# A change to a kernel

A Trainium2 kernel in raw Bass. Each change is traced through the code before it is run; then its result is given, and at the end why.

## The inputs

From the reference program:

~~~python
D_MODEL = 1024
BATCH = 1
SEQ = 1024
DEPTH = 1
DEC_BATCH = 8
DEC_SEQ = 1
PAST_LEN = 8192
PAGE_SIZE = 128
CONV_W = D_MODEL // 2
CONV_K = 3
GLA_HEADS = 4
GLA_V = D_MODEL // 2
GLA_K = GLA_V // 2
GLA_DK = GLA_K // GLA_HEADS
GLA_DV = GLA_V // GLA_HEADS
GLA_RANK = 16
GLA_TAU = 16.0
GLA_CHUNK = 64
MIX_W = CONV_W + GLA_V
IN_COLS = 3 * CONV_W + 2 * GLA_K + 2 * GLA_V + GLA_RANK
IN_SPLITS = (CONV_W, 2 * CONV_W, 3 * CONV_W, 3 * CONV_W + GLA_K, 3 * CONV_W + 2 * GLA_K,
             3 * CONV_W + 2 * GLA_K + GLA_V, 3 * CONV_W + 2 * GLA_K + 2 * GLA_V)
N_MEM = 256
MEM_HEADS = 4
MEM_DH = D_MODEL // MEM_HEADS
N_GROUPS = 4
EXP_PER_GROUP = 4
N_EXPERTS = N_GROUPS * EXP_PER_GROUP
TOP_K_INNER = 2
EXPERT_FF = 256
EPS = 1e-6
kernel_name = "hymba_conv_gla_hiermoe_step"
~~~

The reference program's inputs, by name, type and shape:

~~~text
x_prompt: float32 [1, 1024, 1024]
x_sample: float32 [8, 1, 1024]
state_conv: float32 [1, 8, 2, 512]
state_gla: float32 [1, 8, 4, 64, 128]
cache_mem_k: float32 [1, 8, 256, 4, 256]
cache_mem_v: float32 [1, 8, 256, 4, 256]
mem_prompt: float32 [1, 256, 1024]
norm_mix: float32 [1, 1024]
w_in: float32 [1, 1024, 3088]
conv_w: float32 [1, 3, 512]
gla_gate_up: float32 [1, 16, 256]
gla_gate_b: float32 [1, 256]
gla_out_norm: float32 [1, 512]
w_out: float32 [1, 1024, 1024]
norm_mem: float32 [1, 1024]
w_q: float32 [1, 1024, 1024]
w_k: float32 [1, 1024, 1024]
w_v: float32 [1, 1024, 1024]
w_o: float32 [1, 1024, 1024]
norm_ffn: float32 [1, 1024]
router_group: float32 [1, 1024, 4]
router_group_b: float32 [1, 4]
router_expert: float32 [1, 4, 1024, 4]
router_expert_b: float32 [1, 4, 4]
w_gate: float32 [1, 16, 1024, 256]
w_up: float32 [1, 16, 1024, 256]
w_down: float32 [1, 16, 256, 1024]
norm_final: float32 [1024]
~~~

## The kernel

This version passes the check below. Parts that the changes do not touch are left out, as marked.

~~~python
from contextlib import ExitStack
import concourse.bass as bass
from concourse import mybir
F32 = mybir.dt.float32
F32R = mybir.dt.float32r
BF16 = mybir.dt.bfloat16
I32 = mybir.dt.int32
U32 = mybir.dt.uint32
ALU = mybir.AluOpType
ACT = mybir.ActivationFunctionType
AX = mybir.AxisListType
P = 128
def build(nc, x_prompt, x_sample, state_conv, state_gla, cache_mem_k, cache_mem_v, mem_prompt,
# ... lines 14 to 17 left out
    D = x_prompt.shape[2]
    KB = D // P
    SEQ = x_prompt.shape[1]
    DB = x_sample.shape[0]
    NT = SEQ // P
    TILES = NT + 1
    COLS = SEQ + DB
# ... lines 25 to 29 left out
    QB = HEADS * DK // P
# ... lines 31 to 33 left out
    MEM = mem_prompt.shape[1]
    MB = MEM // P
    MH, DH = 4, D // 4
    NG, EG = 4, 4
    NE = NG * EG
    FF = w_gate.shape[3]
    EPS = 1e-6
    STEPS = 2 * COLS // P + NE
    NSLOT = STEPS * P
    LEAST = COLS // P
    PAD = 1 << 14
    WR = 3
    rows = [P] * NT + [DB]
# ... lines 47 to 51 left out
    def add(kind, i, w, c0, n=P):
# ... lines 53 to 140 left out
    with ctx:
        def sb(name, shape, dt=F32):
            return ctx.enter_context(nc.sbuf_tensor(name, shape, dt))
# ... lines 144 to 147 left out
        def dram(name, shape, dt=F32):
            return nc.dram_tensor(name, shape, dt, kind="Internal").ap()
        d_mkT = dram("d_mkT", [P, KB * MEM])
        d_x1 = dram("d_x1", [COLS, D])
# ... lines 152 to 158 stand in the diff
        w_lo = sb("w_lo", [P, 2, KB, P], F32R)
        RAW = 3
        sizes = dict(feat=KB * COLS, vtm=TILES * VB * P, qk=2 * QB * COLS, zb=QB * COLS, tmp=4 * (COLS + 2),
                     qe=QB * SEQ, raw=RAW * KB * P, S=4 * QB * DV)
        base, tot = {}, 0
# ... lines 164 to 166 left out
        arena = sb("arena", [P, tot])
        def region(k, off=0, n=None, parts=P):
            n = sizes[k] - off if n is None else n
            assert off + n <= sizes[k], (k, off, n)
            return arena[0:parts, base[k] + off:base[k] + off + n]
        ident = sb("ident", [P, P])
        ones = sb("ones", [P, P])
# ... lines 174 to 182 left out
        stT = sb("stT", [P, CB, 2 * DB])
        epsb = sb("epsb", [P, 1])
# ... lines 185 to 191 stand in the diff
        adec = sb("adec", [P, QB, DB])
        L = sb("L", [P, TILES, 20])
        raw = region("raw").rearrange("p (s k n) -> p s k n", s=RAW, k=KB)
        feat = region("feat").rearrange("p (k n) -> p k n", k=KB)
        vtm = region("vtm").rearrange("p (t n) -> p t n", t=TILES)
# ... lines 197 to 200 left out
        S = region("S").rearrange("p (s k v) -> p s k v", s=4, k=QB)
        gain = region("qe", 0, D)
        TW = COLS + 2
        tmp = [region("tmp", i * TW, TW) for i in range(4)]
        xb = [region("tmp", i * TW, D) for i in range(2)]
        hb = [region("tmp", (2 + i) * TW, D) for i in range(2)]
        lrT = region("qk", 3 * COLS, COLS, 16)
        TW = COLS + 2
# ... lines 209 to 211 left out
        sel_a = region("qe", D, DB * P, DB).rearrange("q (b p) -> q b p", b=DB)
        qs = region("S", 0, D, DB)
        cache = [region("tmp", i * MB * D, MB * D).rearrange("p (m d) -> p m d", m=MB) for i in range(2)]
# ... lines 215 to 220 stand in the diff
        grt = region("tmp", 3 * TW + HEADS * P, HEADS * P)
        kdt = [region("tmp", i * QB * P, QB * P) for i in range(2)]
        pT = region("qk", 0, MH * MB * HT).rearrange("p (e n) -> p e n", e=MH * MB)
        pr = [region("zb", i * MH * MEM, MH * MEM).rearrange("p (h m) -> p h m", h=MH) for i in range(2)]
        h3T = [region("zb", i * D, D).rearrange("p (k n) -> p k n", k=KB) for i in range(2)]
        G = [pb("G0", [P, 3, 512]), pb("G1", [P, 3, 512])]
        T = pb("T", [P, 2, 512])
# ... lines 228 to 245 stand in the diff
        x_in = [s["x_in0"], s["x_in1"]]
        N_CONST = 0
        x_out = [s["x_out0"], s["x_out1"]]
        h_out = [s["h_out0"], s["h_out1"]]
        def wait_x_out(eng, j):
            eng.wait_ge(x_out[j % 2], 16 * len([i for i in range(TILES, j + 1) if i % 2 == j % 2]))
        def wait_h_out(eng, j):
            eng.wait_ge(h_out[j % 2], 16 * len([i for i in range(2 * TILES, j + 1) if i % 2 == j % 2]))
# ... lines 254 to 262 left out
            def link(ins):
                count[0] += 1
                ins.then_inc(sm, 1)
                eng.wait_ge(sm, count[0])
# ... lines 267 to 272 left out
        yrows = [y_prompt[0, t * P:(t + 1) * P, :] for t in range(NT)] + [y_sample[:, 0, :]]
        def drows(d, t):
            return d[t * P:t * P + rows[t], :]
# ... lines 276 to 296 left out
        def take(n):
            nonlocal_o[0] += n
            return arena[:, nonlocal_o[0] - n:nonlocal_o[0]]
# ... lines 300 to 318 left out
        ohg, oh1, oh2 = (t3(take(TILES * NG), TILES) for _ in range(3))
        esel, e2, ww, ee = (t3(take(TILES * EG), TILES) for _ in range(4))
        cj = take(NG)
# ... lines 322 to 329 stand in the diff
        tci = sb("tci", [P, NE], I32)
        tab_off = sb("tab_off", [P, STEPS], I32)
        tab_need = sb("tab_need", [P, STEPS], I32)
# ... lines 333 to 339 stand in the diff
        cst = sb("cst", [P, TILES, 4])
        GU = [G[0][:, 0, :], G[1][:, 0, :]]
# ... lines 342 to 351 stand in the diff
        def sp_moe(sp):
            def load_expert(e):
                wv = arena[:, (e % WR) * WSZ:(e % WR + 1) * WSZ]
                gu = wv[:, 0:KB * 2 * FF].rearrange("p (k a f) -> p k a f", k=KB, a=2)
                sp.dma_start(gu[:, :, 0, :], w_gate[0, e].rearrange("(k p) f -> p k f", p=P)).then_inc(wt_in[e % WR], 16)
                sp.dma_start(gu[:, :, 1, :], w_up[0, e].rearrange("(k p) f -> p k f", p=P)).then_inc(wt_in[e % WR], 16)
                sp.dma_start(wv[:, KB * 2 * FF:].rearrange("p (k d) -> p k d", k=FF // P),
                             w_down[0, e].rearrange("(k p) d -> p k d", p=P)).then_inc(wt_in[e % WR], 16)
# ... lines 360 to 373 stand in the diff
                if e + 1 < NE:
                    arrived(e + 1)
                if e + WR < NE:
# ... lines 377 to 380 left out
            rows_out = sp.value_load(tab_last[0:1, 1:2], min_val=16 * LEAST, max_val=8 * STEPS)
            sp.wait_ge(s["moe_done"], steps_done)
            sp.wait_ge(s["y_out0"], rows_out)
# ... lines 384 to 414 stand in the diff
            pool.wait_ge(s["xg_z"], 1)
            def gather(t):
                if t >= 2:
                    pool.wait_ge(s["tx_done"], t - 1)
                pool.indirect_dma_start(out=xg[t % 2], out_offset=None, in_=d_h3,
                                        in_offset=bass.IndirectOffsetOnAxis(ap=tidx[:, t:t + 1].bitcast(U32), axis=0),
                                        bounds_check=COLS - 1, oob_is_err=False).then_inc(s[f"xg_in{t % 2}"], 16)
            def scatter(t):
                pool.wait_ge(s["y_rdy"], t + 1)
                pool.indirect_dma_start(out=d_y, out_offset=bass.IndirectOffsetOnAxis(ap=ridx[:, t:t + 1].bitcast(U32), axis=0),
                                        in_=yb[t % 2], in_offset=None, bounds_check=2 * COLS - 1,
                                        oob_is_err=False).then_inc(s[f"y_out{t % 2}"], 16)
# ... lines 427 to 442 left out
        def pe_moe(pe):
# ... lines 444 to 451 stand in the diff
                pe.wait_ge(s[f"xg_in{b}"], n_in)
# ... lines 453 to 507 left out
        def act_moe(act):
# ... lines 509 to 512 left out
            def rows_in(b, n):
                act.wait_ge(s["tx_done"], n)
                act.copy(hT[b], XT[:, :, :].rearrange("p a (k n) -> p (a k) n", n=P)).then_inc(s["hT_rdy"], 1)
            def gate(b, n):
                act.wait_ge(s["gu_done"], n)
                act.activation(sg[b], GU[b][:, 0:FF], ACT.Silu).then_inc(s["sg_done"], 1)
            def hidden(b, n):
                act.wait_ge(s["ht_done"], n)
                act.copy(hidT[b], HTp).then_inc(s["hidT_rdy"], 1)
            rows_in(0, 1)
            act.wait_ge(s["r_tab"], 1)
# ... lines 524 to 535 left out
            gate(1, last)
            hidden(1, last)
# ... lines 538 to 546 stand in the diff
            link = links["dve"]
            v = nc.vector
# ... lines 549 to 555 stand in the diff
            link(v.memset(valid, 1.0))
            link(v.memset(valid[:, NT:TILES], 0.0))
            link(v.memset(valid[0:DB, NT:TILES], 1.0))
            link(v.memset(tmask, 1.0))
# ... lines 560 to 565 stand in the diff
            def first_max(vals, mx, oh):
                link(v.reduce_max(mx, vals, AX.X))
                link(v.tensor_tensor(oh, vals, bc(mx.unsqueeze(2), [P, TILES, NG]), ALU.is_equal))
# ... lines 569 to 572 left out
            v.tensor_tensor(ee, gl, bc(gmx.unsqueeze(2), [P, TILES, NG]), ALU.subtract).then_inc(s["r_ge"], 1)
# ... lines 574 to 580 left out
            v.tensor_tensor(dlt, m2, m1, ALU.subtract).then_inc(s["r_d"], 1)
# ... lines 582 to 586 left out
            v.tensor_tensor(M, OH1, OH2, ALU.add).then_inc(s["r_M"], 1)
            dve.wait_ge(s["r_gexp"], 1)
            link(v.reduce_sum(gsm, ee, AX.X))
            dve.wait_ge(s["r_dexp"], 1)
# ... lines 591 to 594 left out
            dve.wait_ge(s["r_rank"], 1)
# ... lines 596 to 605 left out
            link(v.tensor_tensor(slotA, T[:, 0, 0:NTE].rearrange("p (t e) -> p t e", t=TILES),
                                 incE.rearrange("p (e t) -> p t e", t=TILES), ALU.add))
            link(v.tensor_tensor(slotA, slotA, bc(tbase.unsqueeze(1), [P, TILES, NE]), ALU.add))
# ... lines 609 to 618 stand in the diff
            link(v.tensor_scalar(tab_need[:, :], est, 1.0, None, ALU.add))
            link(v.tensor_copy(em3, est))
            for j in range(WR, NE, WR):
# ... lines 622 to 625 left out
            link(v.tensor_single_scalar(tab_pairs[:, :], tab_pairs[:, :], 1, ALU.logical_shift_right))
            link(v.tensor_scalar(tab_last[:, 0:1], tab_pairs[:, :], 2.0, 1.0, ALU.mult, ALU.add))
            link(v.tensor_scalar(tab_last[:, 1:2], tab_pairs[:, :], 16.0, None, ALU.mult))
# ... lines 629 to 638 stand in the diff
            def product(b, n, used):
                dve.wait_ge(s["sg_done"], n)
                if used is not None:
                    dve.wait_ge(s["ht_done"], used)
                v.tensor_tensor(hid[b], GU[b][:, FF:2 * FF], sg[b], ALU.mult).then_inc(s["hid_done"], 1)
# ... lines 644 to 659 left out
                        out_rows(1 - b, t + 1, 16 * it)
            last = 2 * pairs
# ... lines 662 to 680 stand in the diff
            link_raw = [0]
            def load_block(n):
                w, c0, width = blocks[n]
                if n >= RAW:
                    sp.wait_ge(s["split_done"], n - RAW + 1)
# ... lines 686 to 717 left out
            for what, i in order:
# ... lines 719 to 762 left out
                elif what == "sq":
# ... lines 764 to 766 left out
                    sp.dma_start(region("vtm", 0, KB * MEM), d_mkT).then_inc(s["mk_in"], 16)
# ... lines 768 to 773 left out
                    for b in range(DB):
                        if b >= 2:
                            sp.wait_ge(s["q_sc"], 2 * b - 2)
                        sp.dma_start(cache[b % 2], cache_mem_k[0, b].rearrange("(m p) h d -> p m (h d)", p=P)).then_inc(s[f"kc_in{b % 2}"], 16)
                    for b in range(DB):
                        sp.wait_ge(s["q_sc"], 2 * DB - (2 if b == 0 else 0))
                        if b >= 2:
                            sp.wait_ge(s["q_o"], b - 1)
                        sp.dma_start(cache[b % 2], cache_mem_v[0, b].rearrange("(m p) h d -> p m (h d)", p=P)).then_inc(s[f"vc_in{b % 2}"], 16)
                elif what == "pv" and i == 1:
# ... lines 784 to 786 left out
                    sp.dma_start(gain, norm_ffn[0].partition_broadcast(P)).then_inc(s["gain_in"], 16)
                    load_x(norm_seq[2 * TILES])
                    load_x(norm_seq[2 * TILES + 1])
            sp_moe(sp)
# ... lines 791 to 798 stand in the diff
        @block.gpsimd
        def _(pool):
            link = chain(pool, s["g_ch"])
# ... lines 802 to 808 stand in the diff
                                    pattern=[[1, P]], channel_multiplier=-1))
            link(pool.affine_select(out=cmask[:, :], in_=cmask[:, :], compare_op=ALU.is_ge, fill=0.0, base=0,
                                    pattern=[[1, P]], channel_multiplier=-1))
# ... lines 812 to 814 left out
            pool.memset(L[:, :, :], 0.0).then_inc(s["masks_rdy"], 1)
            pool_moe(pool)
        @block.tensor
        def _(pe):
# ... lines 819 to 822 left out
            def stream(n, part=(0, KB)):
                kind, b = kinds[n]
                u, slot, width = use(n), n % 2, blocks[n][2]
                if part[0] == 0:
                    pe.wait_ge(s["split_done"], n + 1)
# ... lines 828 to 864 left out
            for what, i in order:
# ... lines 866 to 924 left out
                elif what == "gate":
                    wait_read(pe, at[("lr", 0)])
                    pe.wait_ge(s["const_in"], N_CONST)
                    for b in range(QB):
# ... lines 929 to 933 left out
                        ins.then_inc(s["big_done"], 1)
# ... lines 935 to 949 left out
                elif what == "ga":
                    t = i
# ... lines 952 to 958 stand in the diff
                    for q in range(2):
                        for k in range(QB):
                            ins = pe.matmul(T[:, q, k * P:(k + 1) * P], kT[q * DK:(q + 1) * DK, k, c0:c0 + P],
# ... lines 962 to 1010 left out
                elif what == "gso":
# ... lines 1012 to 1017 left out
                    ins.then_inc(s["gs_o"], 1)
                elif what == "gsm":
                    pe.wait_ge(s["gs_sq"], 1)
                    pe.wait_ge(s["a_rt"], NT)
                    pe.matmul(X[:, 0, 0:HEADS * DB], ones[:, :], gsq[:, 0:HEADS * DB], start=True,
                              stop=True).then_inc(s["gs_ms"], 1)
# ... lines 1024 to 1029 left out
                elif what == "smax":
                    pe.wait_ge(s["q_sc"], 2 * DB)
                    pe.wait_ge(s["s_e"], NT // 2)
# ... lines 1033 to 1035 left out
                elif what == "sprob":
                    pe.wait_ge(s["q_pn"], 1)
                    for m in range(MB):
                        ins = pe.transpose(back[:, 1, m * DB * MH:(m + 1) * DB * MH], sps[:, m * P:(m + 1) * P],
                                           ident[0:DB * MH, 0:DB * MH])
# ... lines 1041 to 1047 stand in the diff
                            if b >= 1:
                                pe.wait_ge(s["q_sc"], 2 * b - 1 + c)
                            pe.matmul(G[c][:, 0, :], sel_a[:, b, :], qs[:, c * 512:(c + 1) * 512], start=True,
                                      stop=True).then_inc(s["q_bc"], 1)
                    def values(b):
# ... lines 1053 to 1063 stand in the diff
                    def scores(t):
                        if t == 0:
                            pe.wait_ge(s["mk_in"], 16)
                        if t >= 2:
                            pe.wait_ge(s["s_e"], t - 1)
# ... lines 1069 to 1105 left out
        def _(act):
# ... lines 1107 to 1163 left out
            def square(i):
# ... lines 1165 to 1176 left out
                act.activation(hb[j % 2][0:r, :], xb[j % 2][0:r, :], ACT.Square,
                               accum_out=ssum[0:r, j, 0:1]).then_inc(s["sq_done"], 1)
# ... lines 1179 to 1206 left out
            for what, i in order:
# ... lines 1208 to 1242 left out
                elif what == "prep":
# ... lines 1244 to 1259 left out
                    act.activation(tmp[1][:, 0:SEQ], tmp[1][:, 0:SEQ], ACT.Exp, scale=-inv).then_inc(s["p_e"], 1)
                elif what == "vT":
                    act.wait_ge(s["v_tr"], i + 1)
                    act.copy(vtm[:, 0:NT, i * P:(i + 1) * P], T[:, :, :].rearrange("p a (t n) -> p (a t) n", n=P)).then_inc(s["vt_ev"], 1)
                    if i == VB - 1:
                        act.wait_ge(s["v_tr"], VB + 1)
                        act.copy(vtm[0:DB, NT, :], T[0:DB, 0, :]).then_inc(s["vt_ev"], 1)
                elif what == "gk":
# ... lines 1268 to 1270 left out
                    act.copy(kdt[i % 2][:, :], X[:, 0, 0:QB * P]).then_inc(s["a_kdt"], 1)
                elif what == "go":
# ... lines 1273 to 1275 left out
                    act.activation(gsq.rearrange("p (q n) -> p q n", q=2), T[:, :, 0:QB * P], ACT.Square).then_inc(s["a_sq"], 1)
# ... lines 1277 to 1280 left out
                    act.activation(grt, X[:, 0, :], ACT.Sqrt, scale=1.0 / DV, bias=epsb[:, 0:1]).then_inc(s["a_rt"], 1)
                elif what == "gso":
# ... lines 1283 to 1289 stand in the diff
                    act.wait_ge(s["gs_ms"], 1)
                    act.wait_ge(s["a_norm"], NT)
                    act.activation(grt[:, 0:n], X[:, 0, 0:n], ACT.Sqrt, scale=1.0 / DV, bias=epsb[:, 0:1]).then_inc(s["gs_rt"], 1)
                elif what == "ysplit":
                    act.wait_ge(s["big_done"], use(at[("g", VB - 1)]) + 1)
                    wait_read(act, at[("cb", CB - 1)])
                    for k in range(KB):
                        if k == CB:
                            act.wait_ge(s["g_used"], VB)
                            act.wait_ge(s["yg_done"], 1)
                        act.copy(act_hi[:, k, :], feat[:, (k + CB) % KB, :]).then_inc(s["ys_hi"], 1)
                elif what == "sq":
                    act.wait_ge(s["q_tr"], 1)
                    act.wait_ge(s["gs_out"], 16 * 2 * QB)
                    act.copy(qs.rearrange("p (a n) -> p a n", a=2), back[0:DB]).then_inc(s["q_ev"], 1)
                elif what == "smax":
                    act.wait_ge(s["q_mx"], 1)
                    act.activation(sps[:, :], back[0:DB * MH, 0, 0:MEM], ACT.Exp, scale=DH ** -0.5, bias=sst[:, 1:2],
# ... lines 1308 to 1317 stand in the diff
                        if t >= 2:
                            act.wait_ge(s["s_tr"], t - 1)
                        pair = (T[:, :, :], back)[t % 2]
                        for h in range(MH):
                            ins = act.activation(pr[t % 2][:, h, :], pair[:, h // 2, (h % 2) * MEM:(h % 2 + 1) * MEM], ACT.Exp,
                                                 scale=DH ** -0.5, bias=smx[:, t % 2, 1, h:h + 1],
                                                 accum_out=smx[:, t % 2, 2, h:h + 1])
                        ins.then_inc(s["s_e"], 1)
# ... lines 1326 to 1333 left out
                    act.copy(pT[:, :, c0:c0 + P], G[0][:, 1:3, :].rearrange("p a (e n) -> p (a e) n", n=P)).then_inc(s["s_pT"], 1)
                elif what == "pv":
                    for k in range(KB):
                        act.wait_ge(s["s_pv"], i * KB + k + 1)
                        act.copy(act_hi[:, k, i * HT:(i + 1) * HT], G[k % 2][:, 0, :]).then_inc(s["s_pvhi"], 1)
            act_moe(act)
        @block.vector
        def _(dve):
# ... lines 1342 to 1348 left out
            def read_out(n):
# ... lines 1350 to 1372 left out
                elif kind == "cb":
                    y = chunks(feat[:, VB + b, :])
                    dve.wait_ge(s["big_done"], u + 1)
                    dve.wait_ge(s["u_used"], b + 1)
                    v.tensor_tensor(y, G[grp[u]][:, :, 0:CH], y, ALU.mult).then_inc(free[grp[u]], 1)
                elif kind == "g":
                    wait_read(dve, n)
                    if b == 0:
                        dve.wait_ge(s["a_norm"], NT)
# ... lines 1382 to 1384 left out
            def evac_lo(f, col0, r):
                dve.wait_ge(s["nhi_done"], f + 1)
                v.tensor_tensor(act_lo[:, :, col0:col0 + r], fwd[f % 2].rearrange("p a (k n) -> p (a k) n", n=P)[:, :, 0:r],
                                act_hi[:, :, col0:col0 + r], ALU.subtract).then_inc(s["nlo_done"], 1)
# ... lines 1389 to 1392 left out
            def residual(i):
# ... lines 1394 to 1396 left out
                r = rows[t]
# ... lines 1398 to 1404 stand in the diff
                same = [x for x in norm_seq if x // TILES == stage]
                p = same.index(i)
                def mean_square(x):
                    jx, rx = nseq[x], rows[x % TILES]
                    dve.wait_ge(s["sq_done"], jx + 1)
                    v.tensor_scalar(ssum[0:rx, jx, 1:2], ssum[0:rx, jx, 0:1], 1.0 / D, EPS, ALU.mult, ALU.add).then_inc(s["ms_done"], 1)
# ... lines 1411 to 1429 left out
            for what, i in order:
# ... lines 1431 to 1505 left out
                elif what == "us":
                    dve.wait_ge(s["a_ds"], NT)
                    v.tensor_copy(sel_g, bcast(ident[0:DB, 0:DB].unsqueeze(2), [DB, DB, P])).then_inc(s["gs_a"], 1)
                elif what == "gsb":
                    for b in (i, i + 1):
                        dve.wait_ge(s["gs_bc"], b + 1)
# ... lines 1512 to 1518 left out
                        ins.then_inc(s["gs_kv"], 1)
                    if i == DB - 2:
                        dve.wait_ge(s["gs_kv"], DB)
                        dve.wait_ge(s["gs_in"], 16 * QB)
# ... lines 1523 to 1528 left out
                        ins.then_inc(s["gs_sn"], 1)
                elif what == "gsm":
                    dve.wait_ge(s["gs_rt"], 1)
# ... lines 1532 to 1538 stand in the diff
                    for h in range(VB):
                        ins = v.scalar_tensor_tensor(feat[:, h, SEQ:COLS], feat[:, h, SEQ:COLS], glag[:, h:h + 1], gsil[:, h, :],
# ... lines 1541 to 1543 left out
                    ins.then_inc(s["yg_done"], 1)
                    for k in range(KB):
                        dve.wait_ge(s["ys_hi"], k + 1)
                        v.tensor_tensor(act_lo[:, k, :], feat[:, (k + CB) % KB, :], act_hi[:, k, :], ALU.subtract).then_inc(s["ys_lo"], 1)
# ... lines 1548 to 1553 stand in the diff
                    dve.wait_ge(s["q_ex"], 1)
                    link(v.reciprocal(sst[:, 3:4], sst[:, 2:3]))
# ... lines 1556 to 1563 stand in the diff
                            dve.wait_ge(s["q_sc"], 2 * b)
                        dve.wait_ge(s[f"kc_in{b % 2}"], 16 * (b // 2 + 1))
                        for c in range(2):
                            dve.wait_ge(s["q_bc"], 2 * b + c + 1)
                            if c == 1:
                                dve.wait_ge(s["q_sc"], 2 * b + 1)
                            for m in range(MB):
                                for j in range(2):
                                    h = 2 * c + j
                                    ins = v.tensor_tensor_reduce(out=kprod, in0=cache[b % 2][:, m, h * DH:(h + 1) * DH],
                                                                 in1=G[c][:, 0, j * DH:(j + 1) * DH], scale=1.0, scalar=0.0,
                                                                 op0=ALU.mult, op1=ALU.add,
                                                                 accum_out=ksc[:, m, b * MH + h:b * MH + h + 1])
                                    if not (m == MB - 1 and j == 1):
                                        link(ins)
                            ins.then_inc(s["q_sc"], 1)
                    def maxima(t):
# ... lines 1581 to 1583 left out
                        v.tensor_scalar(smx[:, t % 2, 1, :], smx[:, t % 2, 0, :], -(DH ** -0.5), None, ALU.mult).then_inc(s["s_mx"], 1)
# ... lines 1585 to 1621 left out
~~~

## The check

Each version is built for the chip and then run in the instruction-level simulator with its race detector on. The run must end, and the outputs must be finite and agree with the reference within bounds. A version can fail by a data race, a semaphore race, a deadlock, NaN or inf, wrong values, a read of memory that it has not written, or a refusal by the build. The simulator fills memory that was never written with NaN and refuses most reads of bytes that still belong to an earlier tile. The race detector takes semaphore waits and drains, with what follows from them, as order. Queue order serves between TensorE's matmuls and transposes, except in the row-tile case below; on another engine it does not order a compute instruction's write after an earlier compute instruction's read, whatever the distance. It also counts as data races, when nothing orders them, two engines on one PSUM bank and 32-partition quadrant, reads included; two matmuls from different row tiles of one tiling mode into one bank and quadrant; and two Pool instructions in which different Q7 cores both read or both write the same 16 partitions, the cores being counted from each operand's start partition. A wait on an engine's compute instruction covers its earlier compute instructions. Most reads of SBUF or PSUM bytes last written under another tensor's name are refused, padding included.

## Change 1, to the kernel above

~~~diff
--- before.py
+++ after.py
@@ -152,7 +152,6 @@
         d_x2 = dram("d_x2", [COLS, D])
         d_h3 = dram("d_h3", [COLS, D])
         d_y = dram("d_y", [2 * COLS, D])
-        d_list = dram("d_list", [NSLOT, 1], I32)
         act_hi = sb("act_hi", [P, KB, COLS], F32R)
         act_lo = sb("act_lo", [P, KB, COLS], F32R)
         w_hi = sb("w_hi", [P, 2, KB, P], F32R)
@@ -185,7 +184,6 @@
         sst = sb("sst", [DB * MH, 4])
         smx = sb("smx", [P, 2, 4, MH])
         ksc = sb("ksc", [P, MB, DB * MH])
-        pTs = sb("pTs", [P, MB, DB * MH])
         sps = sb("sps", [DB * MH, MEM])
         ssum = sb("ssum", [P, 3 * TILES + TILES, 4])
         dec = sb("dec", [P, QB, NCK])
@@ -215,6 +213,8 @@
         mkT = region("vtm", 0, KB * MEM).rearrange("p (k m) -> p k m", k=KB)
         mv_sb = region("vtm", KB * MEM, MB * D).rearrange("p (m d) -> p m d", m=MB)
         kprod = region("vtm", KB * MEM + MB * D, DH)
+        pTz = region("vtm", KB * MEM + MB * D, MB * DB * DB * MH).rearrange("p (m b e) -> p m b e", m=MB, b=DB)
+        so = region("S", 0, D, DB * MH)
         HT = SEQ // 2
         Am = [region("tmp", 2 * TW + i * HEADS * P, HEADS * P).rearrange("p (q k n) -> p q k n", q=2, k=QB) for i in range(2)]
         gsq = region("tmp", 3 * TW, HEADS * P)
@@ -228,18 +228,20 @@
         lower4 = T[:, :, 0:QB * P].rearrange("p q (k n) -> p q k n", k=QB)
         fwd = [T[:, :, :], G[0][:, 1:3, :]]
         back = G[1][:, 1:3, :]
-        names = """const_in ident_rdy ones_rdy masks_rdy raw_in0 raw_in1 raw_in2 hi_done split_done big_done free0 free1
+        def own_head(h):
+            return T[:, 0, 0:KB * DB * MH].rearrange("p (k b e) -> p k b e", k=KB, e=MH)[:, 2 * h:2 * h + 2, :, h]
+        names = """const_in ident_rdy masks_rdy raw_in0 raw_in1 raw_in2 hi_done split_done big_done free0 free1
         x_in0 x_in1 gain_in h_done sq_done ms_done rt_done fwd_done nhi_done nlo_done x_out0 x_out1 h_out0 h_out1 back_done res_done
         mem_in mk_spill mem_tm_tr mem_tm_ev mem_out
         st_in st_tr st_ev u_used g_used us_tr us_ev cs_out z_abs z_ln la_done
         p_d1 p_d2 p_e p_m p_x prep_done v_tr vt_ev
         a_mm a_kd a_cp a_kdt a_ds a_S a_o a_sq a_ms a_rt a_norm
-        gs_in gs_bc gs_kv gs_a gs_sn gs_o gs_oev gs_sq gs_ms gs_rt gs_out yg_done ys_hi ys_lo
+        gs_in gs_bc gs_kv gs_a gs_sn gs_o gs_sq gs_ms gs_rt so_ev so_tr gs_out yg_done ys_hi ys_lo
         mk_in mv_in s_mm s_mx s_e s_p s_tr s_pT s_pv s_pvhi s_pvlo
         kc_in0 kc_in1 vc_in0 vc_in1 q_tr q_ev q_bc q_sc q_t2 q_mx q_ex q_pn q_t3 q_pT q_o q_ohi q_olo
-        r_mm r_L r_ge r_gexp r_d r_dexp r_M r_rank r_slot r_tab iota_rdy l_init l_st l_sc l_in l_f l_tr l_ids
+        r_mm r_L r_ge r_gexp r_d r_dexp r_M r_rank r_slot r_tab iota_rdy l_tr l_ids
         wt_in0 wt_in1 wt_in2 wt_rdy moe_done xg_in0 xg_in1 tx_done hT_rdy gu_done sg_done hid_done ht_done hidT_rdy y_rdy y_out0 y_out1 xg_z
-        c_gain c_in0 c_in1 c_y c_sq c_ms c_rt c_h c_out0 c_out1 a_ch d_ch g_ch""".split()
+        c_gain c_in0 c_in1 c_in2 c_in3 c_y c_sq c_ms c_rt c_h c_out0 c_out1 c_out2 a_ch d_ch g_ch""".split()
         s = {n: sem(n) for n in names}
         raw_in = [s["raw_in0"], s["raw_in1"], s["raw_in2"]]
         free = [s["free0"], s["free1"]]
@@ -322,8 +324,15 @@
         valid, gmx, wmx, gsm, m1, m2, dlt, wt1, wt2, slf = (take(TILES) for _ in range(10))
         tcnt, tend, tbase, one16 = (take(NE) for _ in range(4))
         stepf, est, em3, ec = (take(STEPS) for _ in range(4))
-        lf = take(P)
+        posf = take(P)
+        entry = take(2 * TILES).rearrange("p (c t) -> p c t", c=2)
+        slotpf, slotsf = take(2 * TILES), take(2 * TILES)
         assert nonlocal_o[0] <= tot, (nonlocal_o, tot)
+        n = 2 * TILES
+        at_pos = arena[:, o + 2 * D:o + 2 * D + n * P].rearrange("p (i n) -> p i n", i=n)
+        at_step = arena[:, o + 2 * D + n * P:o + 2 * D + n * (P + STEPS)].rearrange("p (i n) -> p i n", i=n)
+        assert n * (P + STEPS) <= 4 * D + 6 * FF
+        slotp = sb("slotp", [P, 2, TILES], I32)
         slot = sb("slot", [P, 2, TILES], I32)
         rid = sb("rid", [P, TILES, 2], I32)
         stepi = sb("stepi", [P, STEPS], I32)
@@ -333,7 +342,7 @@
         tab_end = sb("tab_end", [P, NE], I32)
         tab_last = sb("tab_last", [P, 2], I32)
         tab_pairs = sb("tab_pairs", [P, 1], I32)
-        lrow = sb("lrow", [STEPS, P], I32)
+        posi = sb("posi", [P, P], I32)
         ridx = sb("ridx", [P, STEPS], I32)
         tidx = sb("tidx", [P, STEPS], I32)
         wcol = sb("wcol", [P, 2, TILES])
@@ -342,10 +351,10 @@
         XT = T
         HTp = G[0][:, 1, 0:FF].rearrange("p (k n) -> p k n", k=FF // P)
         Y = G[1][:, 1:3, :]
-        cy = [arena[:, i * 2 * D:(i + 1) * 2 * D].rearrange("p (r d) -> p r d", r=2) for i in range(2)]
-        cx = [arena[:, (4 + i) * D:(5 + i) * D] for i in range(2)]
-        cg = arena[:, 6 * D:7 * D]
-        co = [arena[:, (7 + i) * D:(8 + i) * D] for i in range(2)]
+        cy = [arena[:, i * 2 * D:(i + 1) * 2 * D].rearrange("p (r d) -> p r d", r=2) for i in range(4)]
+        co = [arena[:, (8 + i) * D:(9 + i) * D] for i in range(3)]
+        cx = [arena[:, (11 + i) * D:(12 + i) * D] for i in range(4)]
+        cg = arena[:, 15 * D:16 * D]
         wt_in = [s["wt_in0"], s["wt_in1"], s["wt_in2"]]
         def step_pairs(eng):
             return eng.value_load(tab_pairs[0:1, 0:1], min_val=0, max_val=STEPS // 2 - LEAST) + LEAST
@@ -360,14 +369,12 @@
             def arrived(e):
                 sp.wait_ge(wt_in[e % WR], 48 * (e // WR + 1))
                 sp.sem_inc(s["wt_rdy"], 1)
-            sp.wait_ge(s["l_st"], 1)
-            sp.dma_start(d_list.rearrange("(a b) o -> a (b o)", a=STEPS), lrow[:, :]).then_inc(s["l_init"], 16)
             sp.wait_ge(s["r_mm"], TILES)
             sp.wait_ge(s["r_L"], TILES)
             for e in range(WR):
+                if e == WR - 1:
+                    sp.wait_ge(s["l_ids"], 1)
                 load_expert(e)
-            sp.wait_ge(s["l_sc"], 16 * 2 * TILES)
-            sp.dma_start(lrow[:, :], d_list.rearrange("(a b) o -> a (b o)", a=STEPS)).then_inc(s["l_in"], 16)
             sp.wait_ge(s["r_tab"], 1)
             arrived(0)
             for e in range(NE):
@@ -384,31 +391,26 @@
             sp.wait_ge(s["y_out1"], rows_out)
             for t in (3 * TILES - 1, 3 * TILES - 2):
                 wait_x_out(sp, t)
-            sp.dma_start(cg, norm_final.partition_broadcast(P)).then_inc(s["c_gain"], 16)
             for t in range(TILES + 2):
+                if t == 1:
+                    sp.dma_start(cg, norm_final.partition_broadcast(P)).then_inc(s["c_gain"], 16)
                 if t < TILES:
                     r = rows[t]
-                    if t >= 2:
-                        sp.wait_ge(s["c_h"], t - 1)
-                    sp.dma_start(cy[t % 2][0:r], d_y[2 * t * P:2 * (t * P + r), :].rearrange("(p r) d -> p r d", r=2)).then_inc(s[f"c_in{t % 2}"], 16)
-                    sp.dma_start(cx[t % 2][0:r, :], drows(d_x2, t)).then_inc(s[f"c_in{t % 2}"], 16)
+                    if t >= 4:
+                        sp.wait_ge(s["c_sq"], t - 3)
+                        sp.wait_ge(s["c_h"], t - 3)
+                    sp.dma_start(cx[t % 4][0:r, :], drows(d_x2, t)).then_inc(s[f"c_in{t % 4}"], 16)
+                    sp.dma_start(cy[t % 4][0:r], d_y[2 * t * P:2 * (t * P + r), :].rearrange("(p r) d -> p r d", r=2)).then_inc(s[f"c_in{t % 4}"], 16)
                 if t >= 2:
-                    sp.wait_ge(s["c_h"], t - 1)
-                    sp.dma_start(yrows[t - 2], co[t % 2][0:rows[t - 2], :]).then_inc(s[f"c_out{t % 2}"], 16)
-            sp.wait_ge(s["c_out0"], 16 * len(range(0, TILES, 2)))
-            sp.wait_ge(s["c_out1"], 16 * len(range(1, TILES, 2)))
+                    u = t - 2
+                    sp.wait_ge(s["c_h"], u + 1)
+                    sp.dma_start(yrows[u], co[u % 3][0:rows[u], :]).then_inc(s[f"c_out{u % 3}"], 16)
+            for i in range(3):
+                sp.wait_ge(s[f"c_out{i}"], 16 * len(range(i, TILES, 3)))
         def pool_moe(pool):
             pool.iota(stepi[:, :], pattern=[[1, STEPS]], base=0, channel_multiplier=0)
+            pool.iota(posi[:, :], pattern=[[1, P]], base=0, channel_multiplier=0)
             pool.iota(rid[:, :, :], pattern=[[2 * P, TILES], [1, 2]], base=0, channel_multiplier=2).then_inc(s["iota_rdy"], 1)
-            pool.wait_ge(s["iota_rdy"], 1)
-            pool.wait_ge(s["l_init"], 16)
-            pool.wait_ge(s["r_slot"], 1)
-            for t in range(TILES):
-                for c in range(2):
-                    r = rows[t]
-                    pool.indirect_dma_start(out=d_list, out_offset=bass.IndirectOffsetOnAxis(ap=slot[0:r, c, t:t + 1].bitcast(U32), axis=0),
-                                            in_=rid[0:r, t, c:c + 1], in_offset=None, bounds_check=NSLOT - 1,
-                                            oob_is_err=False).then_inc(s["l_sc"], 16)
             pool.wait_ge(s["l_ids"], 1)
             wait_h_out(pool, 3 * TILES - 1)
             wait_h_out(pool, 3 * TILES - 2)
@@ -444,8 +446,10 @@
             pe.wait_ge(s["r_M"], 1)
             pe.matmul(T[:, 0, 0:NTE], tri[:, :], M.rearrange("p a b -> p (a b)"), start=True, stop=True)
             pe.matmul(T[:, 1, 0:NTE], ones[:, :], M.rearrange("p a b -> p (a b)"), start=True, stop=True).then_inc(s["r_rank"], 1)
-            pe.wait_ge(s["l_f"], 1)
-            pe.transpose(G[0][:, 2, 0:STEPS], lf[0:STEPS, :], ident[0:STEPS, 0:STEPS]).then_inc(s["l_tr"], 1)
+            pe.wait_ge(s["r_slot"], 1)
+            for i in range(2 * TILES):
+                ins = pe.matmul(G[0][:, 2, 0:STEPS], at_pos[:, i, :], at_step[:, i, :], start=(i == 0), stop=(i == 2 * TILES - 1))
+            ins.then_inc(s["l_tr"], 1)
             pe.wait_ge(s["r_tab"], 1)
             pe.nop().then_inc(s["moe_done"], 1)
             def transpose_rows(b, n_in, hT_used):
@@ -538,9 +542,7 @@
             for t in range(TILES):
                 r = rows[t]
                 act.wait_ge(s["c_y"], t + 1)
-                if t >= 2:
-                    act.wait_ge(s[f"c_out{t % 2}"], 16 * (t // 2))
-                act.activation(co[t % 2][0:r, :], cx[t % 2][0:r, :], ACT.Square, accum_out=cst[0:r, t, 0:1]).then_inc(s["c_sq"], 1)
+                act.activation(cy[t % 4][0:r, 0, :], cx[t % 4][0:r, :], ACT.Square, accum_out=cst[0:r, t, 0:1]).then_inc(s["c_sq"], 1)
                 act.wait_ge(s["c_ms"], t + 1)
                 act.activation(cst[0:r, t, 2:3], cst[0:r, t, 1:2], ACT.Sqrt).then_inc(s["c_rt"], 1)
         def dve_moe(dve):
@@ -549,7 +551,6 @@
             def bc(ap, shape):
                 return ap.to_broadcast(shape)
             dve.wait_ge(s["iota_rdy"], 1)
-            v.memset(lrow[:, :], PAD).then_inc(s["l_st"], 1)
             dve.wait_ge(s["r_L"], TILES)
             for j in range(NG):
                 link(v.memset(cj[:, j:j + 1], float(NG - j)))
@@ -560,6 +561,10 @@
             link(v.memset(t3(tmask, NE)[:, :, 0:1], 0.0))
             link(v.memset(one16, 1.0))
             link(v.tensor_copy(stepf, stepi[:, :]))
+            link(v.tensor_copy(posf, posi[:, :]))
+            link(v.tensor_copy(entry, rid[:, :, :].rearrange("p t c -> p c t")))
+            link(v.tensor_scalar(entry, entry, -float(PAD), None, ALU.add))
+            link(v.tensor_tensor(entry, entry, bc(valid.unsqueeze(1), [P, 2, TILES]), ALU.mult))
             link(v.tensor_tensor(L[:, :, :], L[:, :, :], bc(rb[:, :].unsqueeze(1), [P, TILES, 20]), ALU.add))
             gl = L[:, :, 0:NG]
             el = L[:, :, NG:20].rearrange("p t (g e) -> p t g e", g=NG)
@@ -609,10 +614,15 @@
             for c, OH in enumerate((OH1, OH2)):
                 link(v.tensor_tensor(prod, slotA, OH, ALU.mult))
                 link(v.reduce_sum(slf, prod, AX.X))
-                ins = v.tensor_copy(slot[:, c, :], slf)
-                if c == 0:
-                    link(ins)
-            ins.then_inc(s["r_slot"], 1)
+                link(v.tensor_copy(slot[:, c, :], slf))
+            link(v.tensor_single_scalar(slotp[:, :, :], slot[:, :, :], P - 1, ALU.bitwise_and))
+            link(v.tensor_single_scalar(slot[:, :, :], slot[:, :, :], 7, ALU.logical_shift_right))
+            link(v.tensor_copy(slotpf, slotp[:, :, :].rearrange("p c t -> p (c t)")))
+            link(v.tensor_copy(slotsf, slot[:, :, :].rearrange("p c t -> p (c t)")))
+            n = 2 * TILES
+            link(v.tensor_tensor(at_step, bc(slotsf.unsqueeze(2), [P, n, STEPS]), bc(stepf.unsqueeze(1), [P, n, STEPS]), ALU.is_equal))
+            link(v.tensor_tensor(at_step, at_step, bc(entry.rearrange("p c t -> p (c t)").unsqueeze(2), [P, n, STEPS]), ALU.mult))
+            v.tensor_tensor(at_pos, bc(slotpf.unsqueeze(2), [P, n, P]), bc(posf.unsqueeze(1), [P, n, P]), ALU.is_equal).then_inc(s["r_slot"], 1)
             link(v.tensor_tensor(cmp_, bc(tend.unsqueeze(1), [P, STEPS, NE]), bc(stepf.unsqueeze(2), [P, STEPS, NE]), ALU.is_le))
             link(v.reduce_sum(est, cmp_, AX.X))
             link(v.tensor_scalar(est, est, float(NE - 1), None, ALU.min))
@@ -629,10 +639,8 @@
             link(v.tensor_scalar(tab_pairs[:, :], tab_pairs[:, :], -float(LEAST), None, ALU.add))
             v.tensor_scalar(tab_end[:, :], tend, 1.0, None, ALU.add).then_inc(s["r_tab"], 1)
             dve.wait_ge(s["r_tab"], 1)
-            dve.wait_ge(s["l_in"], 16)
-            v.tensor_copy(lf[0:STEPS, :], lrow[:, :]).then_inc(s["l_f"], 1)
             dve.wait_ge(s["l_tr"], 1)
-            link(v.tensor_copy(ridx[:, :], G[0][:, 2, 0:STEPS]))
+            link(v.tensor_scalar(ridx[:, :], G[0][:, 2, 0:STEPS], float(PAD), None, ALU.add))
             v.tensor_single_scalar(tidx[:, :], ridx[:, :], 1, ALU.logical_shift_right).then_inc(s["l_ids"], 1)
             link(v.memset(xg[0], 0.0))
             v.memset(xg[1], 0.0).then_inc(s["xg_z"], 1)
@@ -662,19 +670,34 @@
             product(1, last, last - 2)
             out_rows(0, last, 16 * (pairs - 1))
             out_rows(1, last + 1, 16 * (pairs - 1))
+            def choice(t, c):
+                r = rows[t]
+                if c == 0:
+                    dve.wait_ge(s[f"c_in{t % 4}"], 32 * (t // 4 + 1))
+                x = cx[t % 4][0:r, :]
+                ins = v.scalar_tensor_tensor(x, cy[t % 4][0:r, c, :], wcol[0:r, c, t:t + 1],
+                                             x, ALU.mult, ALU.add)
+                if c == 0:
+                    link(ins)
+                else:
+                    ins.then_inc(s["c_y"], 1)
+            choice(0, 0)
+            choice(0, 1)
             for t in range(TILES):
                 r = rows[t]
-                dve.wait_ge(s[f"c_in{t % 2}"], 32 * (t // 2 + 1))
-                x = cx[t % 2][0:r, :]
-                link(v.scalar_tensor_tensor(x, cy[t % 2][0:r, 0, :], wcol[0:r, 0, t:t + 1], x, ALU.mult, ALU.add))
-                v.scalar_tensor_tensor(x, cy[t % 2][0:r, 1, :], wcol[0:r, 1, t:t + 1], x, ALU.mult, ALU.add).then_inc(s["c_y"], 1)
+                if t + 1 < TILES:
+                    choice(t + 1, 0)
                 dve.wait_ge(s["c_sq"], t + 1)
                 v.tensor_scalar(cst[0:r, t, 1:2], cst[0:r, t, 0:1], 1.0 / D, EPS, ALU.mult, ALU.add).then_inc(s["c_ms"], 1)
+                if t + 1 < TILES:
+                    choice(t + 1, 1)
                 dve.wait_ge(s["c_rt"], t + 1)
                 link(v.reciprocal(cst[0:r, t, 3:4], cst[0:r, t, 2:3]))
                 if t == 0:
                     dve.wait_ge(s["c_gain"], 16)
-                v.scalar_tensor_tensor(co[t % 2][0:r, :], x, cst[0:r, t, 3:4], cg[0:r, :], ALU.mult, ALU.mult).then_inc(s["c_h"], 1)
+                if t >= 3:
+                    dve.wait_ge(s[f"c_out{t % 3}"], 16 * (t // 3))
+                v.scalar_tensor_tensor(co[t % 3][0:r, :], cx[t % 4][0:r, :], cst[0:r, t, 3:4], cg[0:r, :], ALU.mult, ALU.mult).then_inc(s["c_h"], 1)
         block = ctx.enter_context(nc.Block())
         @block.sync
         def _(sp):
@@ -791,8 +814,8 @@
             sp.wait_ge(s["cs_out"], 16 * 3)
             sp.wait_ge(s["gs_out"], 16 * 2 * QB)
             sp.wait_ge(s["mem_out"], 16 * 2 * MB)
-            wait_x_out(sp, 3 * TILES - 1)
-            wait_x_out(sp, 3 * TILES - 2)
+            wait_x_out(sp, 2 * TILES - 1)
+            wait_x_out(sp, 2 * TILES - 2)
             wait_h_out(sp, 3 * TILES - 1)
             wait_h_out(sp, 3 * TILES - 2)
             sp.wait_ge(s["mk_spill"], 16)
@@ -802,7 +825,7 @@
             link(pool.memset(ident[:, :], 0.0))
             pool.affine_select(out=ident[:, :], in_=ident[:, :], compare_op=ALU.not_equal, fill=1.0, base=0,
                                pattern=[[-1, P]], channel_multiplier=1).then_inc(s["ident_rdy"], 1)
-            pool.memset(ones[:, :], 1.0).then_inc(s["ones_rdy"], 1)
+            link(pool.memset(ones[:, :], 1.0))
             link(pool.memset(tri[:, :], 1.0))
             link(pool.memset(cmask[:, :], 1.0))
             link(pool.affine_select(out=tri[:, :], in_=tri[:, :], compare_op=ALU.is_gt, fill=0.0, base=0,
@@ -952,7 +975,7 @@
                     if t == 0:
                         pe.wait_ge(s["prep_done"], 1)
                         pe.wait_ge(s["vt_ev"], VB + 1)
-                        pe.wait_ge(s["ones_rdy"], 1)
+                        pe.wait_ge(s["masks_rdy"], 1)
                     else:
                         pe.wait_ge(s["a_sq"], t)
                     c0 = t * P
@@ -1041,7 +1064,12 @@
                     ins.then_inc(s["q_t3"], 1)
                     pe.wait_ge(s["q_pT"], 1)
                 elif what == "sout":
-                    pe.wait_ge(s["q_olo"], 1)
+                    pe.wait_ge(s["so_ev"], 1)
+                    pe.wait_ge(s["s_e"], NT)
+                    for k in range(KB):
+                        ins = pe.transpose(T[:, 0, k * DB * MH:(k + 1) * DB * MH], so[:, k * P:(k + 1) * P],
+                                           ident[0:DB * MH, 0:DB * MH])
+                    ins.then_inc(s["so_tr"], 1)
                 elif what == "att":
                     def key_rows(b):
                         for c in range(2):
@@ -1053,11 +1081,10 @@
                         if b == 0:
                             pe.wait_ge(s["s_pvlo"], KB)
                         pe.wait_ge(s[f"vc_in{b % 2}"], 16 * (b // 2 + 1))
-                        for k in range(KB):
+                        for c in range(2):
                             for m in range(MB):
-                                e = b * MH + k * P // DH
-                                ins = pe.matmul(G[0][:, 0, k * DB + b:k * DB + b + 1], cache[b % 2][:, m, k * P:(k + 1) * P],
-                                                pTs[:, m, e:e + 1], start=(m == 0), stop=(m == MB - 1))
+                                ins = pe.matmul(G[c][0:DB * MH, 0, :], pTz[:, m, b, :], cache[b % 2][:, m, c * 512:(c + 1) * 512],
+                                                start=(b == 0 and m == 0), stop=(b == DB - 1 and m == MB - 1))
                         ins.then_inc(s["q_o"], 1)
                     beside = key_rows if i < NT // 2 else values
                     b0 = i % (NT // 2) * PER
@@ -1283,7 +1310,7 @@
                     act.wait_ge(s["gs_o"], 1)
                     n = HEADS * DB
                     act.copy(feat[:, 0:VB, SEQ:COLS].rearrange("p (k q) b -> p q k b", q=2),
-                             T[:, :, 0:QB * DB].rearrange("p q (k b) -> p q k b", k=QB)).then_inc(s["gs_oev"], 1)
+                             T[:, :, 0:QB * DB].rearrange("p q (k b) -> p q k b", k=QB))
                     act.activation(gsq[:, 0:n].rearrange("p (q n) -> p q n", q=2), T[:, :, 0:QB * DB], ACT.Square).then_inc(s["gs_sq"], 1)
                 elif what == "gsm":
                     n = HEADS * DB
@@ -1308,10 +1335,18 @@
                                    accum_out=sst[:, 2:3]).then_inc(s["q_ex"], 1)
                 elif what == "sprob":
                     act.wait_ge(s["q_t3"], 1)
-                    act.copy(pTs[:, :, :], back[:, 1, 0:MB * DB * MH].rearrange("p (m e) -> p m e", m=MB)).then_inc(s["q_pT"], 1)
+                    for b in range(DB):
+                        ins = act.copy(pTz[:, :, b, b * MH:(b + 1) * MH],
+                                       back[:, 1, 0:MB * DB * MH].rearrange("p (m e) -> p m e", m=MB)[:, :, b * MH:(b + 1) * MH])
+                    ins.then_inc(s["q_pT"], 1)
                 elif what == "sout":
                     act.wait_ge(s["q_o"], DB)
-                    act.copy(act_hi[:, :, SEQ:COLS], G[0][:, 0, 0:KB * DB].rearrange("p (k b) -> p k b", k=KB)).then_inc(s["q_ohi"], 1)
+                    act.copy(so[:, 0:512], G[0][0:DB * MH, 0, :])
+                    act.copy(so[:, 512:D], G[1][0:DB * MH, 0, :]).then_inc(s["so_ev"], 1)
+                    act.wait_ge(s["so_tr"], 1)
+                    for h in range(MH):
+                        ins = act.copy(act_hi[:, 2 * h:2 * h + 2, SEQ:COLS], own_head(h))
+                    ins.then_inc(s["q_ohi"], 1)
                 elif what == "att":
                     def probs(t):
                         act.wait_ge(s["s_mx"], t + 1)
@@ -1398,7 +1433,8 @@
                 dve.wait_ge(s["back_done"], (stage - 1) * TILES + t + 1)
                 dve.wait_ge(x_in[j % 2], 16 * (j // 2 + 1))
                 x3 = xb[j % 2][0:r, :].rearrange("p (a n) -> p a n", a=2)
-                v.tensor_tensor(x3, back[0:r], x3, ALU.add).then_inc(s["res_done"], 1)
+                out = xb[j % 2][0:r, :].rearrange("p (a n) -> p a n", a=2)
+                v.tensor_tensor(out, back[0:r], x3, ALU.add).then_inc(s["res_done"], 1)
             def norm_step(i):
                 j, stage, t = nseq[i], i // TILES, i % TILES
                 r = rows[t]
@@ -1532,7 +1568,6 @@
                     n = HEADS * DB
                     link(v.reciprocal(grt[:, 0:n], grt[:, 0:n]))
                     o3 = feat[:, 0:VB, SEQ:COLS].rearrange("p (k q) b -> p q k b", q=2)
-                    dve.wait_ge(s["gs_oev"], 1)
                     link(v.tensor_tensor(o3, o3, grt[:, 0:n].rearrange("p (q k b) -> p q k b", q=2, k=QB), ALU.mult))
                 elif what == "ysplit":
                     dve.wait_ge(s["g_used"], VB)
@@ -1548,6 +1583,8 @@
                 elif what == "sq":
                     v.tensor_copy(sel_a, bcast(ident[0:DB, 0:DB].unsqueeze(2), [DB, DB, P])).then_inc(s["q_ev"], 1)
                 elif what == "smax":
+                    dve.wait_ge(s["q_sc"], 2 * DB)
+                    link(v.memset(pTz, 0.0))
                     dve.wait_ge(s["q_t2"], 1)
                     link(v.reduce_max(sst[:, 0:1], back[0:DB * MH, 0, 0:MEM], AX.X))
                     v.tensor_scalar(sst[:, 1:2], sst[:, 0:1], -(DH ** -0.5), None, ALU.mult).then_inc(s["q_mx"], 1)
@@ -1556,8 +1593,10 @@
                     v.tensor_scalar(sps[:, :], sps[:, :], sst[:, 3:4], None, ALU.mult).then_inc(s["q_pn"], 1)
                 elif what == "sout":
                     dve.wait_ge(s["q_ohi"], 1)
-                    v.tensor_tensor(act_lo[:, :, SEQ:COLS], G[0][:, 0, 0:KB * DB].rearrange("p (k b) -> p k b", k=KB),
-                                    act_hi[:, :, SEQ:COLS], ALU.subtract).then_inc(s["q_olo"], 1)
+                    for h in range(MH):
+                        ins = v.tensor_tensor(act_lo[:, 2 * h:2 * h + 2, SEQ:COLS], own_head(h), act_hi[:, 2 * h:2 * h + 2, SEQ:COLS],
+                                              ALU.subtract)
+                    ins.then_inc(s["q_olo"], 1)
                 elif what == "att":
                     def key_scores(b):
                         if b >= 1:
~~~

### Trace

**Step 1. Inventory, in diff order.**
- `d_list` and `pTs` go.
- `pTz` (arena `vtm`) and `so` (arena `S`, 32 partitions) arrive, with `own_head` over `T` bank 0.
- Semaphores `ones_rdy`, `gs_oev`, `l_init`, `l_st`, `l_sc`, `l_in` and `l_f` go. `so_ev`, `so_tr`, `c_in2`, `c_in3` and `c_out2` come.
- Routing gets `posf`, `entry`, `slotpf`, `slotsf`, `at_pos`, `at_step`, `slotp` and `posi`. `lf` and `lrow` go.
- Combine buffers become `cy` x4, `co` x3, `cx` x4 and `cg`.
- SP drops the list DMAs, gates expert 2 on `l_ids` and re-buffers the tail.
- Pool drops the scatter. PE forms the list by 18 matmuls into `G[0][:, 2, 0:32]`.
- ACT squares into `cy` row 0. DVE builds the one-hots and splits the combine with `choice`.
- The last SP waits on `x_out` weaken. `ones` is covered by `masks_rdy`.
- Sample values accumulate in `G[c][0:32, 0, :]`, are copied to `so` and transposed into `T`.
- `residual` names its own view `out`.

**Step 2. Spaces.** QB=2, VB=4, KB=8, MB=2, DB=8, TILES=9, COLS=1032, STEPS=2064//128+16=32. `pTz` starts at 2048+2048=4096 and needs 2*8*32=512, so it ends at 4608, and `vtm` is 9*4*128=4608: exact fit. `so` takes 1024 of `S`'s 4*2*128=1024. The combine ends at 16D=16384, inside three weight slots of 8*512+2*1024=6144 words (18432). The one-hots take 18*160=2880, under 4096+1536.

**Step 3. `ones`.** Is any early use left bare? PE at `ga` t=0 now waits `masks_rdy`, raised by the Pool memset of `L`, which follows `link(pool.memset(ones...))`. That wait covers it, and the later `gsm` use follows.

**Step 4. `gs_oev`.** ACT copies to `feat`, then squares with `gs_sq`, and later raises `gs_rt` on its Sqrt. DVE waits `gs_rt` before touching `o3`, and the copy is an earlier ACT instruction. Ordered.

**Step 5. `pTz`.** Who else has those bytes? `kprod` is written by DVE in the key scores. `dve.wait_ge(s["q_sc"], 2 * DB)` precedes the linked memset, so the write over a write is ordered. ACT writes diagonal blocks after `q_t3`, which follows `q_pn`, raised by DVE after the memset. PE waits `q_pT`. The off-diagonal zeros are written, so nothing reads NaN. The second half also covers old `vtm[0:8, NT]`. The sample GLA that needs it precedes the key work; its readers are left out, but `kprod` already reused the first half of that row.

**Step 6. Accumulation over samples.** b=0, m=0 starts, and b=7, m=1 stops, per bank. A second start in the same bank and quadrant before the stop would break the sum, as the Trainium skill's PSUM page says. During these steps scores go to `T` and `back` (G1 banks 1, 2) and probability transposes to G0 banks 1, 2. `G[0]` and `G[1]` bank 0 belong to `values` once `s_pvlo` reaches KB, which also frees what `pv` 0 left. For b=3, m=0 the rows of other samples get products with zeros: finite. Output width is 512 fp32, one bank.

**Step 7. `sout`.** ACT waits `q_o` 8 and copies both banks to `so`. The old owner `qs` was read by PE key matmuls, earlier than `q_o`, and `gs_out` was waited at `sq`. PE waits `so_ev` and `s_e` NT, so both `G` banks and `T` are read out before reuse. Eight transposes of [32,128] land at columns 32k. For h=1, `own_head` takes k=2,3 and e=1, columns 32k+4b+1, the right head. ACT writes `act_hi`, and DVE waits `q_ohi` before reading the bank, so ACT and DVE do not collide. PE no longer waits `q_olo` at `sout`. The `pv` 1 matmuls use `G` bank 0, and DVE's later `s_pvlo` increments follow `q_olo` in its program, so a wait on them covers it. The PE lines after `pv` are left out.

**Step 8. List arithmetic.** `rid` is 2(128t+p)+c. `entry` is that less 16384, times `valid`, indexed (c t) exactly like `slot`. Slot 300 gives position 44 and step 2. Each used slot has one contributor, so the sum is a single integer below 2^14 in magnitude, and adding PAD restores it. Empty slots give 16384, and half of that, 8192, exceeds COLS-1, so both indirect DMAs skip them. Invalid rows carry entry 0 whatever their slot. The integer and/shift act on int32 tiles, as `tab_pairs` does.

**Step 9. List ordering.** `posi` is an iota before the one raising `iota_rdy`. Every DVE producer is linked, and the last, `at_pos`, raises `r_slot`. PE waits it. `G[0]` bank 2 was last read by the norm evacuation, before DVE reached routing. DVE reads after `l_tr`. Later owners of those bytes (`hT`, `sg`, `hid`) are written after `tx_done`, behind these matmuls on PE. Expert 2 waiting for `l_ids` makes no cycle: `l_ids` needs no expert weight.

**Step 10. `at_pos` over older bytes.** Could it overwrite `hb` or `xb` while `h_out` or `x_out` DMAs still read them? The 4D+6FF bound suggests it lies within `hT` to `yb`, after `xg`. With `o` at 18432 and regions in dict order, that is words 20480 to 23360, over `xb[1]`, `hb` and `gain`. `xg` itself would lie over `xb` and is cleared by DVE with no printed `x_out` wait. So either the layout differs or an unprinted DVE wait exists. The definition of `o`, the arena loop and the end of the vector block are left out; this stays a risk, not a finding.

**Step 11. Combine.** SP loads tile 4 after `c_sq` 1 and `c_h` 1, which free `cy[0]` (including ACT's scratch) and `cx[0]`. DVE at t=0 runs `choice(1,0)`, waiting `c_in1` 32. At t=3 it waits `c_out0` 16, from the store SP issued in its iteration 2. At t=8 it needs `c_in0` 96 (earlier) and `c_out2` 32, both issued. SP iteration 3 waits `c_h` 2, needing tile 2, already loaded. Gain is issued at iteration 1, before the first `c_h` wait. ACT overwrites `cy` row 0 only after `c_y`, past both choices. The final waits are 48 each. No cycle.

**Step 12. Last waits.** `x_out` at 3*TILES-1 and 3*TILES-2 is still waited inside `sp_moe`, so the weaker closing waits lose nothing.

**Step 13. Weighing.** Nothing printed fails. The riskiest access is the `at_pos`/`at_step` write, whose readers and later owners close through `pe.wait_ge(s["r_slot"], 1)` and `l_tr`, while the earlier DMA reads rest on unseen lines. The forecast is a pass, with a data race as the main alternative.

Verdict before the run: it passes the check (chance of passing: 66 in 100).

### Result

The version failed with a data race.

~~~text
RaceCondition: Single-core race (core 0)
WRITE(arena) without proper synchronization with prior op READ(arena) that updates h_out1 to 64, but this WRITE only waited on h_out1 >= 48. The prior op is SDMA packets on HWDGE queue of SP (qSPDynamicHW) engines 0,1,2,3,4,5,6,7,8,9,10,11,12,13,14,15 (#168 on engine 0).
Prior Instruction I-386 :  SP DMACopy wait:S[h_done]>=26 out=[dt.float32@d_h3_set+917504:[[1024, 128], [1, 1024]]] in=[dt.float32@arena_set+22158:[[29336, 128], [1, 1024]]] queue=qSPDynamicHW mode=Copy oob_is_err=True cce_op=AluOpType.bypass single_packet=False ant_dge_precooked=True  update:S[h_out1]+=16
Current Instruction I-9430 : DVE TensorTensor wait:S[d_ch]>=249 out=[dt.float32@arena_set+22784:[[29336, 128], [1, 576]]] in=[dt.float32@arena_set+28478:[[29336, 128], [1, 18], [0, 32]], dt.float32@arena_set+28186:[[29336, 128], [0, 18], [1, 32]]] op=AluOpType.is_equal  update:S[d_ch]++1
~~~

## Trying a fix

Step 10 left as a risk what the message now shows. I-386 copies 1024 words at arena 22158, `hb[1]`, to `d_h3`; it is the odd-numbered store j=25, raising `h_out1` to 64. I-9430 is the added `at_step` comparison, writing 22784 to 23360; DVE's order covered only 48. `h_done` proves the row computed, not read out. `at_pos`, at 20480 to 22784, also overlaps `xb[1]`, `hb[0]` and `hb[1]`, and the `xg` clear overlaps both `xb`. The removed `l_in` wait likely ordered those earlier SP reads through the rings. DVE must wait for the last two stores of each kind. Before `at_step` is the latest place that precedes all these writes; a wait at `xg` would be too late.

~~~diff
--- before.py
+++ after.py
@@ -621,4 +621,7 @@
             link(v.tensor_copy(slotsf, slot[:, :, :].rearrange("p c t -> p (c t)")))
             n = 2 * TILES
+            for j in (3 * TILES - 1, 3 * TILES - 2):
+                wait_x_out(dve, j)
+                wait_h_out(dve, j)
             link(v.tensor_tensor(at_step, bc(slotsf.unsqueeze(2), [P, n, STEPS]), bc(stepf.unsqueeze(1), [P, n, STEPS]), ALU.is_equal))
             link(v.tensor_tensor(at_step, at_step, bc(entry.rearrange("p c t -> p (c t)").unsqueeze(2), [P, n, STEPS]), ALU.mult))
~~~

DVE now waits for `h_out0` 80, `h_out1` 64 and both `x_out` counts of 144, so every store from the overlaid buffers has finished. These are final counts, so no later increment can disturb the waits. The stores need only norm and residual work that precedes routing, so no cycle is expected. No space is added. The main remaining risk is a later fault in the list, expert or combine code that this race hid; a pass is more likely. Chance of passing: 84 in 100.

The patched version passed the check.

The run confirms that the added waits end the reported race; the patched version was not run on a chip. The `h_out` pair cures the fault. The `x_out` pair is more order than the message calls for: "DVE must wait for the last two stores of each kind" is shown by the message only for `h_out1`; for `h_out0` and `x_out` it rests on the computed overlap of `at_pos` and the `xg` clear with their buffers. The store lines are left out, so whether the `h_out` pair already orders the `x_out` reads through the rings is not shown. The removed `l_in` wait stood after `r_tab`, behind the place of the table writes, so keeping it would not have ordered them. Overlap of the table writes with these stores is given up.

## Why change 1 failed

A semaphore that reports a row computed does not report that its store has read it. By the Trainium skill's DMA page, the full completion count of that store shows it; so does the full completion of a later DMA that writes on every ring the store used, since a later packet's write comes after an earlier packet's read in one ring. Before the change, these bytes were next written behind `tx_done`, after the gathers and so after Pool's `wait_h_out` pair. The one-hot tables come before `l_ids`, on which that pair depends. A chip could store one-hot values in `d_h3` and feed them to the experts; how often is not known.

The trace in hindsight. Step 10 went wrong. It derived "words 20480 to 23360, over `xb[1]`, `hb` and `gain`", which agrees with the message. It then argued "either the layout differs or an unprinted DVE wait exists", because `xg` would overlap `xb` without a printed wait. That is an argument by analogy: an order that covers the `x_out` stores need not reach the last `h_out` stores. It also missed a third case that the diff prints: in the version before, the `xg` clear stood behind the `l_in` wait, on a DMA that `sp_moe` queues after SP's main loop, and the change took that wait away.

The printed evidence was the Pool pair of `wait_h_out` calls after `l_ids`, with no such call beside the printed table writes.

Step 9's claims about the producers, PE's read and the later owners stand; the readers of the bytes before the write were left to step 10. Step 13 named this write as the riskiest access and said that "the earlier DMA reads rest on unseen lines", but the forecast was still a pass, and so trusted a wait on the last `h_out` store that does not exist. A slip without effect is in step 8: "below 2^14 in magnitude" is off by one, since the entry of row 0 and choice 0 is -16384; adding PAD still gives 0.

To carry over. When a change puts scratch earlier in the program over arena bytes that outgoing DMAs read, compute the overlap. Then find the writer's own path to the last store's full semaphore count, or to the full completion of a later DMA that writes on every ring that store used; a wait that depends on the write comes too late.
